# A change to a kernel

A Trainium2 kernel in raw Bass. Each change is traced through the code before it is run; then its result is given, and at the end why.

## The inputs

From the reference program:

~~~python
D_MODEL = 1024
BATCH = 1
SEQ = 512
DEPTH = 1
GRID_W = 64
NA_HEADS = 8
NA_HEAD_DIM = 64
NA_WIDTH = NA_HEADS * NA_HEAD_DIM
NA_WIN_ROWS = 8
NA_WIN_COLS = 16
DIFF_HEADS = 4
DIFF_HEAD_DIM = 64
DIFF_V_DIM = 2 * DIFF_HEAD_DIM
DIFF_QK = DIFF_HEADS * 2 * DIFF_HEAD_DIM
DIFF_WIDTH = DIFF_HEADS * DIFF_V_DIM
MIX_WIDTH = NA_WIDTH + DIFF_WIDTH
IN_WIDTH = 3 * NA_WIDTH + 2 * DIFF_QK + DIFF_WIDTH
IN_SPLITS = (NA_WIDTH, 2 * NA_WIDTH, 3 * NA_WIDTH, 3 * NA_WIDTH + DIFF_QK, 3 * NA_WIDTH + 2 * DIFF_QK)
ATTN_BLOCK = 128
T5_BUCKETS = 32
T5_MAX_DIST = 128
PEER_HEADS = 8
PEER_NKEYS = 128
PEER_N = PEER_NKEYS * PEER_NKEYS
PEER_DKEY = 256
PEER_TOPK = 16
PEER_CHUNK = 128
LN_EPS = 1e-5
DN_ALPHA = (2.0 * DEPTH) ** 0.25
DN_BETA = (8.0 * DEPTH) ** -0.25
NEG_BIG = -1e30
kernel_name = "hybrid_natten_diffattn_peer_encoder"
_drawn_inputs = setup_inputs
def setup_inputs(seed: int = 0) -> dict:
    key = jax.random.key(seed)
    ks = jax.random.split(key, 24)
    nrm = jax.random.normal
    f32 = jnp.float32
    d = D_MODEL
    return {
        "x": nrm(ks[0], (BATCH, SEQ, d), f32),
        "c": nrm(ks[1], (BATCH, d), f32),
        "w_ada": nrm(ks[2], (DEPTH, d, 6 * d), f32) * (0.2 * d ** -0.5),
        "b_ada": nrm(ks[3], (DEPTH, 6 * d), f32) * 0.01,
        "w_in": nrm(ks[4], (DEPTH, d, IN_WIDTH), f32) * d ** -0.5,
        "w_out": nrm(ks[5], (DEPTH, MIX_WIDTH, d), f32) * (MIX_WIDTH ** -0.5 * DN_BETA),
        "na_rpb": nrm(ks[6], (DEPTH, NA_HEADS, 2 * NA_WIN_ROWS - 1, 2 * NA_WIN_COLS - 1), f32) * 0.1,
        "t5_bias": nrm(ks[7], (T5_BUCKETS, DIFF_HEADS), f32) * 0.1,
        "lambda_q1": nrm(ks[8], (DEPTH, DIFF_HEAD_DIM), f32) * 0.1,
        "lambda_k1": nrm(ks[9], (DEPTH, DIFF_HEAD_DIM), f32) * 0.1,
        "lambda_q2": nrm(ks[10], (DEPTH, DIFF_HEAD_DIM), f32) * 0.1,
        "lambda_k2": nrm(ks[11], (DEPTH, DIFF_HEAD_DIM), f32) * 0.1,
        "diff_subln": 1.0 + 0.02 * nrm(ks[12], (DEPTH, DIFF_V_DIM), f32),
        "ln1_g": 1.0 + 0.02 * nrm(ks[13], (DEPTH, d), f32),
        "ln1_b": 0.02 * nrm(ks[14], (DEPTH, d), f32),
        "w_query": nrm(ks[15], (DEPTH, d, PEER_HEADS * PEER_DKEY), f32) * d ** -0.5,
        "sub_keys": nrm(ks[16], (DEPTH, 2, PEER_NKEYS, PEER_DKEY // 2), f32) * (PEER_DKEY // 2) ** -0.5,
        "expert_down": nrm(ks[17], (DEPTH, PEER_N, d), f32) * d ** -0.5,
        "expert_up": nrm(ks[18], (DEPTH, PEER_N, d), f32) * DN_BETA,
        "ln2_g": 1.0 + 0.02 * nrm(ks[19], (DEPTH, d), f32),
        "ln2_b": 0.02 * nrm(ks[20], (DEPTH, d), f32),
    }
def setup_inputs(seed=0):
    import zlib
    import numpy as np
    out = dict(_drawn_inputs(seed))
    spreads = {}
    factors = {'na_rpb': 2.71,
     'lambda_k1': 4.971,
     'lambda_q2': 5.427,
     'diff_subln': 2.797,
     'ln2_g': 2.835,
     'ln2_b': 2.949}
    for name, (base, spread) in spreads.items():
        noise = np.random.default_rng([zlib.crc32(name.encode()), seed]).standard_normal(out[name].shape)
        drawn = base * np.exp(spread * noise) if base else spread * noise
        out[name] = __import__('jax').numpy.asarray(drawn.astype(out[name].dtype))
    for name, factor in factors.items():
        out[name] = (out[name] * factor).astype(out[name].dtype)
    return out
~~~

## The kernel

This version passes the check below. Parts that the changes do not touch are left out, as marked.

~~~python
import math
from contextlib import ExitStack
import numpy as np
import concourse.bass as bass
from concourse import mybir
F32 = mybir.dt.float32
U32 = mybir.dt.uint32
ALU = mybir.AluOpType
ACT = mybir.ActivationFunctionType
AX_X = mybir.AxisListType.X
P = 128
D = 1024
SEQ = 512
TILES = SEQ // P
KB = D // P
HALF = 512
GRID_W = 64
GRID_H = SEQ // GRID_W
NA_HEADS, DH = 8, 64
WIN_ROWS, WIN_COLS = 8, 16
RPB_R, RPB_C = 2 * WIN_ROWS - 1, 2 * WIN_COLS - 1
DIFF_HEADS = 4
T5_BUCKETS, T5_MAX_DIST = 32, 128
PEER_HEADS, NKEYS, TOPK = 8, 128, 16
LN_EPS = 1e-5
ALPHA = 2.0 ** 0.25
LAMBDA_INIT = 0.8 - 0.6 * math.exp(-0.0)
NEG_BIG = -1e30
REMOVED = -3.4e38
T5_SPAN = SEQ + 3 * P
BANKS = 8
WSLOTS = 5
ADA_CHUNKS, IN_CHUNKS = 12, 6
ADA_FIRST = 4
STREAM = [("ada", i) for i in range(ADA_FIRST)]
# ... lines 36 to 38 left out
CHUNKS = len(STREAM)
ATT = [(t, h) for t in range(TILES) for h in range(NA_HEADS + DIFF_HEADS)]
NA_BIAS_SLOT = [0, 1]
T5_SLOT = 2
OUT_SLOT = [3, 4]
QUERY_SLOT = [0, 1, 2, 3]
DOWN_SLOTS, UP_SLOTS = 8, 16
HEADS = TILES * PEER_HEADS
LAG = 4
def maps_of(a):
    return 1 if ATT[a][1] < NA_HEADS else 2
# ... lines 50 to 72 left out
GROUPS = phase_a_groups()
INDEX = {g: i for i, g in enumerate(GROUPS)}
ON_DVE = ("ada", "scores", "values", "out")
def evacuated(g):
    on_dve = GROUPS[g][0] in ON_DVE
    return on_dve, sum((GROUPS[i][0] in ON_DVE) == on_dve for i in range(g + 1))
LAST_PROJ = INDEX[("proj", (STREAM.index(("proj", IN_CHUNKS - 1)), IN_CHUNKS - 1, 3))]
LAST_ADA = INDEX[("ada", (CHUNKS - 1, ADA_CHUNKS - 1, 0))]
EVAC = [evacuated(g) for g in range(len(GROUPS))]
MAPS_BEFORE = [sum(maps_of(b) for b in range(a)) for a in range(len(ATT) + 1)]
DIFFS_BEFORE = [sum(maps_of(b) == 2 for b in range(a)) for a in range(len(ATT) + 1)]
def build(nc, x, c, w_ada, b_ada, w_in, w_out, na_rpb, t5_bias, lambda_q1, lambda_k1, lambda_q2,
# ... lines 85 to 87 left out
    with ctx:
        def sb(name, shape, dt=F32):
            return ctx.enter_context(nc.sbuf_tensor(name, shape, dt))
        def sem(name):
            return ctx.enter_context(nc.semaphore(name))
        x_sb = sb("x_sb", [P, TILES, D])
# ... lines 94 to 96 left out
        key_scores = big[:, at:at + 8192].rearrange("p (h n) -> p h n", h=TILES * PEER_HEADS)
        ln_tmp = big[:, at:at + 2 * D].rearrange("p (a d) -> p a d", a=2)
        region_h = big[:, at + 2 * D:at + 2 * D + KB * SEQ]
        misc = big[:, at + 2 * D + KB * SEQ:at + 2 * D + KB * SEQ + 4096]
        region_qw = big[:, 0:region_q + region_w]
        region_v = sb("region_v", [P, TILES, D])
        mods = sb("mods", [P, 4, D])
        ident = sb("ident", [P, P])
        keys_t = sb("keys_t", [P, 2, NKEYS])
        subln = sb("subln", [P, P])
        expert_idx = sb("expert_idx", [P, TILES * PEER_HEADS * TOPK], U32)
        weights = sb("weights", [P, TILES * PEER_HEADS * TOPK])
        small = sb("small", [P, 64])
        stats = sb("stats", [P, 2, 6])
        h_t = region_h[:, :].rearrange("p (k s) -> p k s", k=KB)
        mixed = region_h[:, :].rearrange("p (t d) -> p t d", t=TILES)
        t5_stage = region_h[:, :].rearrange("p (h j) -> p h j", h=DIFF_HEADS)
        ln2_rows = mods[:, 1:3, :]
# ... lines 115 to 128 left out
        t5_bias_sb = w_flat[T5_SLOT][:, 0:DIFF_HEADS * T5_SPAN].rearrange("p (h j) -> p h j", h=DIFF_HEADS)
        downs = [region_qw[:, i * D:(i + 1) * D] for i in range(4)] + [w_flat[4][:, i * D:(i + 1) * D] for i in range(4)]
        ups = region_qw[:, region_q:region_q + UP_SLOTS * D].rearrange("p (r d) -> p r d", d=D)
        zeros = region_qw[:, 7168:7168 + HALF]
        diag = region_qw[:, 7680:8192].rearrange("p (r m) -> p r m", r=4)
        na_place_sb = mods[0:T5_BUCKETS, :, :].rearrange("p t d -> p (t d)")
        v_sb = region_v
        u_sb = region_v
# ... lines 137 to 145 left out
        best_v = misc[:, 2368:2384]
# ... lines 147 to 149 left out
        found = misc[:, 2656:2688].rearrange("p (a k) -> p a k", a=2)
        best_j = misc[:, 2688:2704].bitcast(U32)
        gate_exps = misc[:, 2816:2848].rearrange("p (r k) -> p r k", r=2)
        gate_arg = misc[:, 2848:2880].rearrange("p (r k) -> p r k", r=2)
        cand = misc[:, 2944:3200]
        match = misc[:, 3200:3712].rearrange("p (a k e) -> p a k e", a=2, k=TOPK)
        iota16 = sb("iota16", [P, TOPK])
        dots = misc[:, 3712:3744].rearrange("p (r k) -> p r k", r=2)
        acts = misc[:, 3744:3776].rearrange("p (r k) -> p r k", r=2)
        slot_w = misc[:, 3776:3808].rearrange("p (r k) -> p r k", r=2)
        gate_sum = misc[:, 3808:3810]
# ... lines 161 to 166 left out
        mean_var = small[:, 34:36]
        var4 = small[:, 36:40]
        rstd4 = small[:, 40:44]
        neg_half = small[:, 44:48]
        neg_lambda = small[:, 48:49]
        lam = small[:, 49:51]
        inv_o = small[:, 51:52]
        row_max = small[:, 52:58]
        lam_in = ln_tmp[:, 0, 0:4 * DH].rearrange("p (a d) -> p a d", a=4)
        bank = [ctx.enter_context(nc.psum_tensor(f"bank{i}", [P, HALF], F32)) for i in range(BANKS)]
        na_scr = nc.dram_tensor("na_scr", [GRID_W * NA_HEADS * RPB_R * GRID_W], F32, kind="Internal")
        t5_scr = nc.dram_tensor("t5_scr", [DIFF_HEADS * P * (D + 1)], F32, kind="Internal")
# ... lines 179 to 185 left out
        act_evac = sem("act_evac")
# ... lines 187 to 208 left out
        max_ready = sem("max_ready")
        ada_summed = sem("ada_summed")
        idx_ready = sem("idx_ready")
        gate_ready = sem("gate_ready")
        pool_paced = sem("pool_paced")
        dve_paced = sem("dve_paced")
        down_idx_copied = sem("down_idx_copied")
        up_idx_copied = sem("up_idx_copied")
        down_in = [sem(f"down_in{i}") for i in range(DOWN_SLOTS)]
        up_in = [sem(f"up_in{i}") for i in range(UP_SLOTS)]
        down_free = sem("down_free")
        up_free = sem("up_free")
        act_done = sem("act_done")
        weight_done = sem("weight_done")
        weight_copied = sem("weight_copied")
        diag_done = sem("diag_done")
        slot_summed = sem("slot_summed")
        zero_set = sem("zero_set")
        tile_summed = sem("tile_summed")
        sum_read = sem("sum_read")
        var2_ready = sem("var2_ready")
        sqrt_done = sem("sqrt_done")
        y_ready = sem("y_ready")
        stored = sem("stored")
# ... lines 233 to 237 left out
        def _(sp):
            sp.dma_start(x_sb[:, :, :], x[0].rearrange("(t p) d -> p t d", p=P)).then_inc(x_in, 16)
            sp.dma_start(c_col, c.rearrange("a (k p) -> p (a k)", p=P), allow_slow_non_contiguous=True).then_inc(tables_in, 16)
            sp.dma_start(na_place_sb, na_place).then_inc(tables_in, 16)
            sp.dma_start(t5_place_sb, t5_place).then_inc(tables_in, 16)
            sp.dma_start(t5_lhs, t5_bias).then_inc(tables_in, 16)
            sp.dma_start(keys_nat, sub_keys[0].rearrange("a n k -> n a k")).then_inc(tables_in, 16)
            sp.wait_ge(ones_set, 1)
            sp.dma_start(rpb_t[0:RPB_C, :], na_rpb[0].rearrange("h r c -> c (h r)"), allow_slow_non_contiguous=True).then_inc(rpb_in, 16)
            for i, v in enumerate((lambda_q1, lambda_k1, lambda_q2, lambda_k2)):
                sp.dma_start(lam_in[:, i, :], v[0].partition_broadcast(P)).then_inc(rows_in, 16)
# ... lines 249 to 251 left out
            def chunk_used(n):
                kind, i = STREAM[n]
                if kind == "ada":
                    sp.wait_ge(ada_summed, i + 1)
                else:
                    sp.wait_ge(pe_group, INDEX[("proj", (n, i, 3))] + 1)
            def load_chunk(n):
                kind, i = STREAM[n]
                src = (w_ada if kind == "ada" else w_in)[0, :, i * HALF:(i + 1) * HALF]
                if n >= WSLOTS:
                    chunk_used(n - WSLOTS)
                sp.dma_start(w_slot[n % WSLOTS], src.rearrange("(k p) n -> p k n", p=P))\
                  .then_inc(w_in_slot[n % WSLOTS], 16)
# ... lines 265 to 279 left out
            def load_na_bias(t):
                for half in range(2):
                    r = 2 * t + half
                    sp.dma_start(w_flat[NA_BIAS_SLOT[t % 2]][64 * half:64 * half + 64, :].rearrange("p (h s) -> p h s", h=NA_HEADS),
                                 bass.AP(na_scr, (WIN_ROWS - 1 - r) * GRID_W,
                                         [[NA_HEADS * RPB_R * GRID_W, GRID_W], [RPB_R * GRID_W, NA_HEADS],
                                          [1, SEQ]])).then_inc(na_bias_in[t % 2], 16)
# ... lines 287 to 323 left out
        def _(pool):
            steps = [0]
            def link(ins):
                steps[0] += 1
                ins.then_inc(pool_step, 1)
                pool.wait_ge(pool_step, steps[0])
            nc.gpsimd.memset(rpb_t, 1.0).then_inc(ones_set, 1)
            link(nc.gpsimd.memset(ident[:, :], 0.0))
            nc.gpsimd.affine_select(out=ident[:, :], in_=ident[:, :], compare_op=ALU.not_equal, fill=1.0,
                                    base=0, pattern=[[-1, P]], channel_multiplier=1).then_inc(consts, 1)
            nc.gpsimd.iota(iota16[:, :], [[1, TOPK]], base=0, channel_multiplier=0,
                           allow_small_or_imprecise_dtypes=True).then_inc(consts, 1)
            link(nc.gpsimd.memset(neg_half, -0.5))
            n = 0
            for width in [1] * TILES + [DIFF_HEADS] * TILES + [1] * (2 * TILES):
                pool.wait_ge(var_ready, n + 1)
                link(nc.gpsimd.tensor_scalar(var4[:, 0:width], var4[:, 0:width], LN_EPS, None, ALU.add))
                nc.gpsimd.tensor_tensor(rstd4[:, 0:width], var4[:, 0:width], neg_half[:, 0:width],
                                        ALU.pow).then_inc(rstd_ready, 1)
                n += 1
            def gather_downs(head, k):
                pool.wait_ge(idx_ready, head + 1)
                nc.gpsimd.tensor_copy(cur_idx[:, k, :], expert_idx[:, bass.ds(head * TOPK, TOPK)])\
                  .then_inc(down_idx_copied, 1)
                pool.wait_ge(down_idx_copied, head + 1)
                for j in range(TOPK):
                    if j % 4 == 0:
                        pool.wait_ge(down_free, head * TOPK + j + 4)
                        pool.sem_inc(pool_paced, 1)
                    nc.gpsimd.indirect_dma_start(
                        downs[j % DOWN_SLOTS], None, expert_down[0],
                        bass.IndirectOffsetOnAxis(cur_idx[:, k, j:j + 1], 0)).then_inc(down_in[j % DOWN_SLOTS], 16)
            def gather_ups(head, k):
                nc.gpsimd.tensor_copy(cur_idx[:, 2 + k, :], expert_idx[:, bass.ds(head * TOPK, TOPK)])\
                  .then_inc(up_idx_copied, 1)
                pool.wait_ge(up_idx_copied, head + 1)
                for j in range(TOPK):
                    if j % 4 == 0:
                        pool.wait_ge(up_free, head * TOPK + j + 4)
                        pool.sem_inc(pool_paced, 1)
                    nc.gpsimd.indirect_dma_start(
                        ups[:, j, :], None, expert_up[0],
                        bass.IndirectOffsetOnAxis(cur_idx[:, 2 + k, j:j + 1], 0)).then_inc(up_in[j], 16)
            with pool.Fori(0, LAG // 2) as pair:
                for k in range(2):
                    gather_downs(pair * 2 + k, k)
            with pool.Fori(0, (HEADS - LAG) // 2) as pair:
                for k in range(2):
                    gather_downs(pair * 2 + k + LAG, k)
                    gather_ups(pair * 2 + k, k)
            with pool.Fori((HEADS - LAG) // 2, HEADS // 2) as pair:
                for k in range(2):
                    gather_ups(pair * 2 + k, k)
        @block.tensor
        def _(pe):
            def product(ps, pairs):
                last = None
                for i, (a, b) in enumerate(pairs):
                    last = nc.tensor.matmul(ps, a, b, start=(i == 0), stop=(i == len(pairs) - 1))
                return last
# ... lines 384 to 386 left out
            for g, (kind, args) in enumerate(GROUPS):
# ... lines 388 to 461 left out
                elif kind == "u_t":
                    t, s = args
                    pe.wait_ge(u_ready, t + 1)
                    for i in range(4):
                        k = 4 * s + i
                        last = nc.tensor.transpose(ps[:, i * P:(i + 1) * P], u_sb[:, t, k * P:(k + 1) * P], ident[:, :])
                elif kind == "query":
                    t, b = args
                    slot = QUERY_SLOT[b]
                    if b == 0:
                        pe.wait_ge(act_evac, EVAC[INDEX[("u_t", (t, 1))]][1])
                    if t == 0:
                        pe.wait_ge(w_in_slot[slot], 16 * 5)
                    for i in range(4):
                        last = product(ps[:, i * P:(i + 1) * P],
                                       [(w_slot[slot][:, k, i * P:(i + 1) * P], u_t[:, k, :]) for k in range(KB)])
                elif kind == "key_scores":
                    t, b = args
                    pe.wait_ge(act_evac, EVAC[INDEX[("query", (t, b))]][1])
                    for i in range(4):
                        last = nc.tensor.matmul(ps[:, i * P:(i + 1) * P], query_t[:, 4 * b + i, :],
                                                keys_t[:, i % 2, :], start=True, stop=True)
                last.then_inc(pe_group, 1)
            pe.wait_ge(pe_group, len(GROUPS))
            pe.sem_inc(up_free, UP_SLOTS)
            pe.wait_ge(zero_set, 1)
            pe.wait_ge(act_evac, EVAC[-1][1])
            with pe.Fori(0, TILES) as t:
                pe.wait_ge(sum_read, t + 1)
                for s in range(2):
                    nc.tensor.matmul(bank[s][:, :], zeros[:, 0:P], zeros, start=True, stop=False)
                with pe.Fori(0, PEER_HEADS // 2) as pair:
                    for k in range(2):
                        for j in range(TOPK):
                            at = (t * (PEER_HEADS // 2) + pair) * 2 * TOPK + k * TOPK + j
                            pe.wait_ge(diag_done, at + 1)
                            pe.wait_ge(up_in[j], ((t * (PEER_HEADS // 2) + pair) * 2 + k + 1) * 16)
                            for s in range(2):
                                last = nc.tensor.matmul(bank[s][:, :], diag[:, j % 4, :],
# ... lines 501 to 503 left out
                for s in range(2):
                    last = nc.tensor.matmul(bank[s][:, :], zeros[:, 0:P], zeros, start=False, stop=True)
                last.then_inc(tile_summed, 1)
        @block.scalar
        def _(act):
            act.wait_ge(tables_in, 80)
            nc.scalar.activation(c_exp, c_col, ACT.Exp, scale=-1.0).then_inc(c_exp_done, 1)
            act.wait_ge(lam_sum, 2)
            nc.scalar.activation(lam, lam, ACT.Exp).then_inc(lam_exp, 1)
            for g, (kind, args) in enumerate(GROUPS):
                ps = bank[g % BANKS]
# ... lines 515 to 541 left out
                elif kind == "proj":
                    _, which, b = args
                    if (which, b) == (0, 0):
                        act.wait_ge(na_written, 16)
                    if which % 3 == 2:
                        dst = v_sb[:, b, (which // 3) * HALF:(which // 3 + 1) * HALF]
# ... lines 548 to 563 left out
                elif kind == "key_scores":
                    t, b = args
                    at = t * PEER_HEADS + 2 * b
                    if (t, b) == (0, 0):
                        act.wait_ge(u_ready, TILES)
                    dst = key_scores[:, at:at + 2, :].rearrange("p h n -> p (h n)")
                nc.scalar.activation(dst, ps if kind in ("keys_t", "na_table", "h_t") else ps[:, :], ACT.Copy, scale=scale).then_inc(act_evac, 1)
            def front(head, k):
                act.wait_ge(gate_ready, head + 1)
                nc.scalar.activation(gate_exps[:, k, :], gate_arg[:, k, :], ACT.Exp,
                                     accum_out=gate_sum[:, k:k + 1]).then_inc(act_done, 1)
                act.wait_ge(down_free, (head + 1) * TOPK + DOWN_SLOTS)
                nc.scalar.activation(acts[:, k, :], dots[:, k, :], ACT.Gelu).then_inc(act_done, 1)
            def diagonals(head, k):
                act.wait_ge(weight_done, head + 1)
                nc.scalar.activation(slot_w[:, k, :], weights[:, bass.ds(head * TOPK, TOPK)], ACT.Copy)\
                  .then_inc(weight_copied, 1)
                act.wait_ge(weight_copied, head + 1)
                for j in range(TOPK):
                    act.wait_ge(up_free, head * TOPK + j + UP_SLOTS - 4 + 1)
                    nc.scalar.activation(diag[:, j % 4, :], ident[:, :], ACT.Copy,
                                         scale=slot_w[:, k, j:j + 1]).then_inc(diag_done, 1)
            def finish_tile(t):
                act.wait_ge(var2_ready, t + 1)
                nc.scalar.activation(rstd4[:, 0:1], mean_var[:, 1:2], ACT.Sqrt, bias=var4[:, 0:1]).then_inc(sqrt_done, 1)
            with act.Fori(0, LAG // 2) as pair:
                for k in range(2):
                    front(pair * 2 + k, k)
            with act.Fori(0, TILES - 1) as t:
                with act.Fori(0, PEER_HEADS // 2) as pair:
                    for k in range(2):
                        head = t * PEER_HEADS + pair * 2 + k
                        front(head + LAG, k)
                        diagonals(head, k)
                finish_tile(t)
            with act.Fori((HEADS - PEER_HEADS) // 2, (HEADS - LAG) // 2) as pair:
                for k in range(2):
                    front(pair * 2 + k + LAG, k)
                    diagonals(pair * 2 + k, k)
            with act.Fori((HEADS - LAG) // 2, HEADS // 2) as pair:
                for k in range(2):
                    diagonals(pair * 2 + k, k)
            finish_tile(TILES - 1)
        @block.vector
        def _(dve):
            v = nc.vector
            steps = [0]
            norms = [0]
            def link(ins):
                steps[0] += 1
                ins.then_inc(dve_step, 1)
                dve.wait_ge(dve_step, steps[0])
            def statistics(src):
                for s in range(2):
                    last = v.bn_stats(stats[:, s, :], src[:, s * HALF:(s + 1) * HALF])
                link(last)
                link(v.bn_aggr(mean_var, stats[:, :, :]))
            def rsqrt_var(width):
                norms[0] += 1
                dve.wait_ge(rstd_ready, norms[0])
            def normalise(dst, src):
                statistics(src)
                v.tensor_copy(var4[:, 0:1], mean_var[:, 1:2]).then_inc(var_ready, 1)
                rsqrt_var(1)
                link(v.tensor_scalar(dst, src, mean_var[:, 0:1], rstd4[:, 0:1], ALU.subtract, ALU.mult))
            v.memset(ones, 1.0)
            dve.wait_ge(tables_in, 80)
            v.tensor_copy(t5_rep, t5_lhs.unsqueeze(2).to_broadcast([T5_BUCKETS, DIFF_HEADS, P])).then_inc(c_ready, 2)
            dve.wait_ge(c_exp_done, 1)
            link(v.tensor_scalar_add(c_exp, c_exp, 1.0))
# ... lines 634 to 750 left out
            def step(base, ins):
                local[0] += 1
                ins.then_inc(dve_step, 1)
                dve.wait_ge(dve_step, base + local[0])
            def step_alone(base, ins):
                step(base, ins)
                dve.sem_inc(dve_paced, 1)
            def choose_head(base, at):
                local[0] = 0
                step_alone(base, v.tensor_copy(head_scores, key_scores_of(at)))
                for a in range(2):
                    s = head_scores[:, a, :]
                    step_alone(base, v.max(top_v[:, a, 0:8], s))
                    step_alone(base, v.max_index(top_i[:, a, 0:8], top_v[:, a, 0:8], s))
                    step_alone(base, v.match_replace(s, top_v[:, a, 0:8], s, REMOVED))
                    step_alone(base, v.max(top_v[:, a, 8:16], s))
                    step_alone(base, v.max_index(top_i[:, a, 8:16], top_v[:, a, 8:16], s))
                step_alone(base, v.tensor_tensor(cand.rearrange("p (i j) -> p i j", i=TOPK),
                                           top_v[:, 0, :].unsqueeze(2).to_broadcast([P, TOPK, TOPK]),
                                           top_v[:, 1, :].unsqueeze(1).to_broadcast([P, TOPK, TOPK]), ALU.add))
                step_alone(base, v.max(best_v[:, 0:8], cand))
                step_alone(base, v.max_index(best_j[:, 0:8], best_v[:, 0:8], cand))
                step_alone(base, v.match_replace(cand, best_v[:, 0:8], cand, REMOVED))
                step_alone(base, v.max(best_v[:, 8:16], cand))
                step_alone(base, v.max_index(best_j[:, 8:16], best_v[:, 8:16], cand))
                v.tensor_scalar(best_ju[:, 0, :], best_j, 4, None, ALU.logical_shift_right)
                v.tensor_scalar(best_ju[:, 1, :], best_j, 15, None, ALU.bitwise_and)
                step(base, v.tensor_copy(top_if, top_i))
                step(base, v.tensor_copy(best_jf, best_ju))
                step(base, v.tensor_tensor(match.rearrange("p a k e -> p (a k) e"),
                                           best_jf.rearrange("p a k -> p (a k)").unsqueeze(2)
                                           .to_broadcast([P, 2 * TOPK, TOPK]),
                                           iota16[:, :].unsqueeze(1).to_broadcast([P, 2 * TOPK, TOPK]), ALU.is_equal))
                step(base, v.tensor_tensor(match, match, top_if.unsqueeze(2).to_broadcast([P, 2, TOPK, TOPK]), ALU.mult))
                step(base, v.tensor_reduce(found, match, AX_X, ALU.add))
                v.scalar_tensor_tensor(out=expert_idx[:, at * TOPK:(at + 1) * TOPK] if isinstance(at, int)
                                       else expert_idx[:, bass.ds(at * TOPK, TOPK)],
                                       in0=found[:, 0, :], scalar=float(NKEYS), in1=found[:, 1, :],
                                       op0=ALU.mult, op1=ALU.add).then_inc(idx_ready, 1)
            def key_scores_of(at):
                return key_scores[:, bass.ds(at, 1), :].rearrange("p h (a n) -> p (h a) n", a=2)
            def choose(head, k, base):
                choose_head(base, head)
                step(base, v.tensor_tensor(gate_arg[:, k, :], best_v, best_v[:, 0:1].to_broadcast([P, TOPK]),
                                           ALU.subtract))
                dve.sem_inc(gate_ready, 1)
                assert local[0] == CHOOSE_STEPS
            def dots_and_weights(pair, tile, base, choose_last=True):
                u_row = u_sb[:, tile, :] if isinstance(tile, int) else \
                    u_sb[:, bass.ds(tile, 1), :].rearrange("p a d -> p (a d)")
                v.tensor_copy(u_cur, u_row).then_inc(dve_step, 1)
                dve.wait_ge(dve_step, base + 1)
                dve.sem_inc(dve_paced, 1)
                base = base + 1
                for k in range(2):
                    head = pair * 2 + k
                    for j in range(TOPK):
                        slot = j % DOWN_SLOTS
                        dve.wait_ge(down_in[slot], (head * 2 + j // DOWN_SLOTS + 1) * 16)
                        v.tensor_tensor_reduce(out=downs[slot], in0=downs[slot], in1=u_cur, scale=1.0,
                                               scalar=0.0, op0=ALU.mult, op1=ALU.add,
                                               accum_out=dots[:, k, j:j + 1]).then_inc(down_free, 1)
                    if k == 0 or choose_last:
                        choose(head + 1, 1 - k, base)
                        base = base + CHOOSE_STEPS
                    dve.wait_ge(act_done, (head + 1) * 2)
                    local[0] = 0
                    step(base, v.reciprocal(gate_sum[:, k:k + 1], gate_sum[:, k:k + 1]))
                    base = base + 1
                    v.scalar_tensor_tensor(out=weights[:, head * TOPK:(head + 1) * TOPK] if isinstance(head, int)
                                           else weights[:, bass.ds(head * TOPK, TOPK)], in0=gate_exps[:, k, :],
                                           scalar=gate_sum[:, k:k + 1], in1=acts[:, k, :],
                                           op0=ALU.mult, op1=ALU.mult).then_inc(weight_done, 1)
            dve.wait_ge(consts, 2)
            dve.wait_ge(act_evac, EVAC[INDEX[("key_scores", (0, 0))]][1])
            v.memset(zeros, 0.0).then_inc(zero_set, 1)
            v.memset(var4[:, 0:1], LN_EPS)
            dve.sem_inc(sum_read, 1)
            dve.sem_inc(down_free, DOWN_SLOTS)
            first = steps[0]
            choose(0, 0, first)
            dve.wait_ge(act_evac, EVAC[INDEX[("key_scores", (0, 3))]][1])
            def finish_tile(t, base):
                local[0] = 0
                y = ln_tmp[:, 0, :]
                dve.wait_ge(tile_summed, t + 1)
                for s in range(2):
                    last = v.tensor_tensor(y[:, s * HALF:(s + 1) * HALF], bank[s][:, :],
                                           mods[:, 3, s * HALF:(s + 1) * HALF], ALU.mult)
                last.then_inc(sum_read, 1)
                dve.wait_ge(sum_read, t + 2)
                step(base, v.scalar_tensor_tensor(out=y, in0=x_sb[:, bass.ds(t, 1), :].rearrange("p a d -> p (a d)"),
                                                  scalar=ALPHA, in1=y, op0=ALU.mult, op1=ALU.add))
                for s in range(2):
                    last = v.bn_stats(stats[:, s, :], y[:, s * HALF:(s + 1) * HALF])
                step(base, last)
                dve.sem_inc(dve_paced, 1)
                v.bn_aggr(mean_var, stats[:, :, :]).then_inc(var2_ready, 1)
                dve.wait_ge(sqrt_done, t + 1)
                step(base, v.reciprocal(rstd4[:, 1:2], rstd4[:, 0:1]))
                step(base, v.tensor_scalar(y, y, mean_var[:, 0:1], rstd4[:, 1:2], ALU.subtract, ALU.mult))
                step(base, v.tensor_tensor(y, y, ln2_rows[:, 0, :], ALU.mult))
                assert local[0] == NORM_STEPS
                dve.wait_ge(y_free, t + 1)
                v.tensor_tensor(ln_tmp[:, 1, :], y, ln2_rows[:, 1, :], ALU.add).then_inc(y_ready, 1)
            first += CHOOSE_STEPS
            with dve.Fori(0, LAG // 2) as pair:
                dots_and_weights(pair, 0, first + pair * PAIR_STEPS)
            first += LAG // 2 * PAIR_STEPS
            dve.wait_ge(ln2_in, 32)
            dve.wait_ge(act_evac, EVAC[INDEX[("key_scores", (TILES - 1, 3))]][1])
            pairs = PEER_HEADS // 2
            with dve.Fori(0, TILES - 1) as t:
                base = first + t * TILE_STEPS
                with dve.Fori(0, (PEER_HEADS - LAG) // 2) as pair:
                    dots_and_weights(t * pairs + pair + LAG // 2, t, base + pair * PAIR_STEPS)
                base = base + (PEER_HEADS - LAG) // 2 * PAIR_STEPS
                with dve.Fori(0, LAG // 2) as pair:
                    dots_and_weights((t + 1) * pairs + pair, t + 1, base + pair * PAIR_STEPS)
                finish_tile(t, base + LAG // 2 * PAIR_STEPS)
            first += (TILES - 1) * TILE_STEPS
            with dve.Fori(0, (PEER_HEADS - LAG) // 2 - 1) as pair:
                dots_and_weights(pair + (TILES - 1) * pairs + LAG // 2, TILES - 1, first + pair * PAIR_STEPS)
            first += ((PEER_HEADS - LAG) // 2 - 1) * PAIR_STEPS
            dots_and_weights(HEADS // 2 - 1, TILES - 1, first, choose_last=False)
            finish_tile(TILES - 1, first + PAIR_STEPS - CHOOSE_STEPS)
CHOOSE_STEPS, NORM_STEPS = 23, 5
PAIR_STEPS = 1 + 2 * (CHOOSE_STEPS + 1)
TILE_STEPS = PEER_HEADS // 2 * PAIR_STEPS + NORM_STEPS
def finish_maps(v, dve, link, a, row_inv, row_sum, exp_done, neg_lambda, probs, diff_done):
    lo = (a % 3) * 2
    n = maps_of(a)
    dve.wait_ge(exp_done, MAPS_BEFORE[a + 1])
    link(v.reciprocal(row_inv[:, lo:lo + n], row_sum[:, lo:lo + n]))
    if n == 2:
        link(v.tensor_tensor(row_inv[:, lo + 1:lo + 2], row_inv[:, lo + 1:lo + 2], neg_lambda, ALU.mult))
        link(v.tensor_scalar(probs[:, a % 3, 1, :], probs[:, a % 3, 1, :], row_inv[:, lo + 1:lo + 2], None, ALU.mult))
        v.scalar_tensor_tensor(out=probs[:, a % 3, 0, :], in0=probs[:, a % 3, 0, :], scalar=row_inv[:, lo:lo + 1],
                               in1=probs[:, a % 3, 1, :], op0=ALU.mult, op1=ALU.add).then_inc(diff_done, 1)
def na_placement():
    col = np.arange(GRID_W)
    start = np.clip(col - WIN_COLS // 2, 0, GRID_W - WIN_COLS)
    valid = (col[None] >= start[:, None]) & (col[None] < start[:, None] + WIN_COLS)
    off = np.clip(col[None] - col[:, None], -(WIN_COLS - 1), WIN_COLS - 1) + WIN_COLS - 1
    place = np.zeros((T5_BUCKETS, GRID_W, GRID_W), np.float32)
    for o in range(RPB_C):
        place[o] = (off == o) & valid
    place[RPB_C] = np.where(valid, 0.0, NEG_BIG)
    return place.reshape(T5_BUCKETS, GRID_W * GRID_W)
def t5_placement():
    rel = np.arange(D) - (SEQ - 1)
    half = T5_BUCKETS // 2
    exact = half // 2
    n = np.abs(rel)
    far = np.maximum(n, 1).astype(np.float32)
    large = exact + (np.log(far / np.float32(exact)) / np.float32(math.log(T5_MAX_DIST / exact))
                     * np.float32(half - exact)).astype(np.int32)
    bucket = np.where(rel > 0, half, 0) + np.where(n < exact, n, np.minimum(large, half - 1))
    return (bucket[None] == np.arange(T5_BUCKETS)[:, None]).astype(np.float32)
_INS = ["x", "c", "w_ada", "b_ada", "w_in", "w_out", "na_rpb", "t5_bias", "lambda_q1", "lambda_k1",
        "lambda_q2", "lambda_k2", "diff_subln", "ln1_g", "ln1_b", "w_query", "sub_keys", "expert_down",
        "expert_up", "ln2_g", "ln2_b"]
def kernel(**inputs):
# ... lines 914 to 920 left out
    for name, a in given.items():
        arrays[f"in_{name}"] = a
        args.append(nc.dram_tensor(f"in_{name}", a.shape, mybir.dt.from_np(a.dtype), kind="ExternalInput").ap())
    args.append(nc.dram_tensor("out_x", (1, SEQ, D), F32, kind="ExternalOutput").ap())
# ... lines 925 to 928 left out
~~~

## The check

Each version is built for the chip and then run in the instruction-level simulator with its race detector on. The run must end, and the outputs must be finite and agree with the reference within bounds. A version can fail by a data race, a semaphore race, a deadlock, NaN or inf, wrong values, a read of memory that it has not written, or a refusal by the build. The simulator fills memory that was never written with NaN and refuses most reads of bytes that still belong to an earlier tile.

## Change 1, to the kernel above

~~~diff
--- before.py
+++ after.py
@@ -105,7 +105,6 @@
         keys_t = sb("keys_t", [P, 2, NKEYS])
         subln = sb("subln", [P, P])
         expert_idx = sb("expert_idx", [P, TILES * PEER_HEADS * TOPK], U32)
-        weights = sb("weights", [P, TILES * PEER_HEADS * TOPK])
         small = sb("small", [P, 64])
         stats = sb("stats", [P, 2, 6])
         h_t = region_h[:, :].rearrange("p (k s) -> p k s", k=KB)
@@ -129,8 +128,10 @@
         t5_bias_sb = w_flat[T5_SLOT][:, 0:DIFF_HEADS * T5_SPAN].rearrange("p (h j) -> p h j", h=DIFF_HEADS)
         downs = [region_qw[:, i * D:(i + 1) * D] for i in range(4)] + [w_flat[4][:, i * D:(i + 1) * D] for i in range(4)]
         ups = region_qw[:, region_q:region_q + UP_SLOTS * D].rearrange("p (r d) -> p r d", d=D)
-        zeros = region_qw[:, 7168:7168 + HALF]
-        diag = region_qw[:, 7680:8192].rearrange("p (r m) -> p r m", r=4)
+        zeros = region_qw[:, 4096:4096 + HALF]
+        diag = region_qw[:, 4608:5120].rearrange("p (r m) -> p r m", r=4)
+        gate_arg = region_qw[:, 7168:7680]
+        weights = dots_all = region_qw[:, 7680:8192]
         na_place_sb = mods[0:T5_BUCKETS, :, :].rearrange("p t d -> p (t d)")
         v_sb = region_v
         u_sb = region_v
@@ -150,7 +151,6 @@
         found = misc[:, 2656:2688].rearrange("p (a k) -> p a k", a=2)
         best_j = misc[:, 2688:2704].bitcast(U32)
         gate_exps = misc[:, 2816:2848].rearrange("p (r k) -> p r k", r=2)
-        gate_arg = misc[:, 2848:2880].rearrange("p (r k) -> p r k", r=2)
         cand = misc[:, 2944:3200]
         match = misc[:, 3200:3712].rearrange("p (a k e) -> p a k e", a=2, k=TOPK)
         iota16 = sb("iota16", [P, TOPK])
@@ -172,6 +172,7 @@
         lam = small[:, 49:51]
         inv_o = small[:, 51:52]
         row_max = small[:, 52:58]
+        sums = ln_tmp[:, 0, :]
         lam_in = ln_tmp[:, 0, 0:4 * DH].rearrange("p (a d) -> p a d", a=4)
         bank = [ctx.enter_context(nc.psum_tensor(f"bank{i}", [P, HALF], F32)) for i in range(BANKS)]
         na_scr = nc.dram_tensor("na_scr", [GRID_W * NA_HEADS * RPB_R * GRID_W], F32, kind="Internal")
@@ -209,7 +210,6 @@
         max_ready = sem("max_ready")
         ada_summed = sem("ada_summed")
         idx_ready = sem("idx_ready")
-        gate_ready = sem("gate_ready")
         pool_paced = sem("pool_paced")
         dve_paced = sem("dve_paced")
         down_idx_copied = sem("down_idx_copied")
@@ -218,6 +218,7 @@
         up_in = [sem(f"up_in{i}") for i in range(UP_SLOTS)]
         down_free = sem("down_free")
         up_free = sem("up_free")
+        dots_done = sem("dots_done")
         act_done = sem("act_done")
         weight_done = sem("weight_done")
         weight_copied = sem("weight_copied")
@@ -226,6 +227,7 @@
         zero_set = sem("zero_set")
         tile_summed = sem("tile_summed")
         sum_read = sem("sum_read")
+        sums_free = sem("sums_free")
         var2_ready = sem("var2_ready")
         sqrt_done = sem("sqrt_done")
         y_ready = sem("y_ready")
@@ -485,9 +487,8 @@
             pe.wait_ge(pe_group, len(GROUPS))
             pe.sem_inc(up_free, UP_SLOTS)
             pe.wait_ge(zero_set, 1)
-            pe.wait_ge(act_evac, EVAC[-1][1])
             with pe.Fori(0, TILES) as t:
-                pe.wait_ge(sum_read, t + 1)
+                pe.wait_ge(sum_read, t * 2 + 2)
                 for s in range(2):
                     nc.tensor.matmul(bank[s][:, :], zeros[:, 0:P], zeros, start=True, stop=False)
                 with pe.Fori(0, PEER_HEADS // 2) as pair:
@@ -569,11 +570,11 @@
                     dst = key_scores[:, at:at + 2, :].rearrange("p h n -> p (h n)")
                 nc.scalar.activation(dst, ps if kind in ("keys_t", "na_table", "h_t") else ps[:, :], ACT.Copy, scale=scale).then_inc(act_evac, 1)
             def front(head, k):
-                act.wait_ge(gate_ready, head + 1)
-                nc.scalar.activation(gate_exps[:, k, :], gate_arg[:, k, :], ACT.Exp,
+                act.wait_ge(dots_done, head + 1)
+                nc.scalar.activation(gate_exps[:, k, :], gate_arg[:, bass.ds(head * TOPK, TOPK)], ACT.Exp,
                                      accum_out=gate_sum[:, k:k + 1]).then_inc(act_done, 1)
-                act.wait_ge(down_free, (head + 1) * TOPK + DOWN_SLOTS)
-                nc.scalar.activation(acts[:, k, :], dots[:, k, :], ACT.Gelu).then_inc(act_done, 1)
+                nc.scalar.activation(acts[:, k, :], dots_all[:, bass.ds(head * TOPK, TOPK)], ACT.Gelu)\
+                  .then_inc(act_done, 1)
             def diagonals(head, k):
                 act.wait_ge(weight_done, head + 1)
                 nc.scalar.activation(slot_w[:, k, :], weights[:, bass.ds(head * TOPK, TOPK)], ACT.Copy)\
@@ -583,27 +584,33 @@
                     act.wait_ge(up_free, head * TOPK + j + UP_SLOTS - 4 + 1)
                     nc.scalar.activation(diag[:, j % 4, :], ident[:, :], ACT.Copy,
                                          scale=slot_w[:, k, j:j + 1]).then_inc(diag_done, 1)
-            def finish_tile(t):
+            def take_sums(t):
+                act.wait_ge(sums_free, t + 1)
+                act.wait_ge(tile_summed, t + 1)
+                for s in range(2):
+                    nc.scalar.activation(sums[:, s * HALF:(s + 1) * HALF], bank[s][:, :], ACT.Copy).then_inc(sum_read, 1)
+            def deviation(t):
                 act.wait_ge(var2_ready, t + 1)
                 nc.scalar.activation(rstd4[:, 0:1], mean_var[:, 1:2], ACT.Sqrt, bias=var4[:, 0:1]).then_inc(sqrt_done, 1)
-            with act.Fori(0, LAG // 2) as pair:
+            def weigh(pair):
                 for k in range(2):
                     front(pair * 2 + k, k)
+                    diagonals(pair * 2 + k, k)
+            nc.scalar.activation(zeros.rearrange("p (a m) -> p a m", a=4), ident[:, :].unsqueeze(1)
+                                 .to_broadcast([P, 4, P]), ACT.Copy, scale=0.0).then_inc(zero_set, 1)
+            act.sem_inc(sum_read, 2)
+            pairs = PEER_HEADS // 2
+            weigh(0)
             with act.Fori(0, TILES - 1) as t:
-                with act.Fori(0, PEER_HEADS // 2) as pair:
-                    for k in range(2):
-                        head = t * PEER_HEADS + pair * 2 + k
-                        front(head + LAG, k)
-                        diagonals(head, k)
-                finish_tile(t)
-            with act.Fori((HEADS - PEER_HEADS) // 2, (HEADS - LAG) // 2) as pair:
-                for k in range(2):
-                    front(pair * 2 + k + LAG, k)
-                    diagonals(pair * 2 + k, k)
-            with act.Fori((HEADS - LAG) // 2, HEADS // 2) as pair:
-                for k in range(2):
-                    diagonals(pair * 2 + k, k)
-            finish_tile(TILES - 1)
+                with act.Fori(1, pairs) as pair:
+                    weigh(t * pairs + pair)
+                take_sums(t)
+                weigh(t * pairs + pairs)
+                deviation(t)
+            with act.Fori((TILES - 1) * pairs + 1, TILES * pairs) as pair:
+                weigh(pair)
+            take_sums(TILES - 1)
+            deviation(TILES - 1)
         @block.vector
         def _(dve):
             v = nc.vector
@@ -789,13 +796,21 @@
                                        op0=ALU.mult, op1=ALU.add).then_inc(idx_ready, 1)
             def key_scores_of(at):
                 return key_scores[:, bass.ds(at, 1), :].rearrange("p h (a n) -> p (h a) n", a=2)
-            def choose(head, k, base):
+            def choose(head, base):
                 choose_head(base, head)
-                step(base, v.tensor_tensor(gate_arg[:, k, :], best_v, best_v[:, 0:1].to_broadcast([P, TOPK]),
+                step(base, v.tensor_tensor(at_head(gate_arg, head), best_v, best_v[:, 0:1].to_broadcast([P, TOPK]),
                                            ALU.subtract))
-                dve.sem_inc(gate_ready, 1)
                 assert local[0] == CHOOSE_STEPS
-            def dots_and_weights(pair, tile, base, choose_last=True):
+            def at_head(a, head):
+                return a[:, head * TOPK:(head + 1) * TOPK] if isinstance(head, int) else a[:, bass.ds(head * TOPK, TOPK)]
+            def weigh(head, k, base):
+                dve.wait_ge(act_done, (head + 1) * 2)
+                local[0] = 0
+                step(base, v.reciprocal(gate_sum[:, k:k + 1], gate_sum[:, k:k + 1]))
+                v.scalar_tensor_tensor(out=at_head(weights, head), in0=gate_exps[:, k, :],
+                                       scalar=gate_sum[:, k:k + 1], in1=acts[:, k, :],
+                                       op0=ALU.mult, op1=ALU.mult).then_inc(weight_done, 1)
+            def heads(pair, tile, base, weighs=True, choose_last=True):
                 u_row = u_sb[:, tile, :] if isinstance(tile, int) else \
                     u_sb[:, bass.ds(tile, 1), :].rearrange("p a d -> p (a d)")
                 v.tensor_copy(u_cur, u_row).then_inc(dve_step, 1)
@@ -810,73 +825,78 @@
                         v.tensor_tensor_reduce(out=downs[slot], in0=downs[slot], in1=u_cur, scale=1.0,
                                                scalar=0.0, op0=ALU.mult, op1=ALU.add,
                                                accum_out=dots[:, k, j:j + 1]).then_inc(down_free, 1)
+                    dve.wait_ge(down_free, (head + 1) * TOPK + DOWN_SLOTS)
+                    v.tensor_copy(at_head(dots_all, head), dots[:, k, :]).then_inc(dots_done, 1)
+                    if weighs:
+                        weigh(head - LAG, k, base)
+                        base = base + 1
                     if k == 0 or choose_last:
-                        choose(head + 1, 1 - k, base)
+                        choose(head + 1, base)
                         base = base + CHOOSE_STEPS
-                    dve.wait_ge(act_done, (head + 1) * 2)
-                    local[0] = 0
-                    step(base, v.reciprocal(gate_sum[:, k:k + 1], gate_sum[:, k:k + 1]))
-                    base = base + 1
-                    v.scalar_tensor_tensor(out=weights[:, head * TOPK:(head + 1) * TOPK] if isinstance(head, int)
-                                           else weights[:, bass.ds(head * TOPK, TOPK)], in0=gate_exps[:, k, :],
-                                           scalar=gate_sum[:, k:k + 1], in1=acts[:, k, :],
-                                           op0=ALU.mult, op1=ALU.mult).then_inc(weight_done, 1)
             dve.wait_ge(consts, 2)
             dve.wait_ge(act_evac, EVAC[INDEX[("key_scores", (0, 0))]][1])
-            v.memset(zeros, 0.0).then_inc(zero_set, 1)
             v.memset(var4[:, 0:1], LN_EPS)
             dve.sem_inc(sum_read, 1)
             dve.sem_inc(down_free, DOWN_SLOTS)
             first = steps[0]
-            choose(0, 0, first)
+            choose(0, first)
             dve.wait_ge(act_evac, EVAC[INDEX[("key_scores", (0, 3))]][1])
-            def finish_tile(t, base):
+            def residual(t, base):
                 local[0] = 0
-                y = ln_tmp[:, 0, :]
-                dve.wait_ge(tile_summed, t + 1)
+                dve.wait_ge(sum_read, t * 2 + 4)
+                step(base, v.tensor_tensor(sums, sums, mods[:, 3, :], ALU.mult))
+                step(base, v.scalar_tensor_tensor(out=sums, in0=x_sb[:, t, :] if isinstance(t, int) else
+                                                  x_sb[:, bass.ds(t, 1), :].rearrange("p a d -> p (a d)"),
+                                                  scalar=ALPHA, in1=sums, op0=ALU.mult, op1=ALU.add))
                 for s in range(2):
-                    last = v.tensor_tensor(y[:, s * HALF:(s + 1) * HALF], bank[s][:, :],
-                                           mods[:, 3, s * HALF:(s + 1) * HALF], ALU.mult)
-                last.then_inc(sum_read, 1)
-                dve.wait_ge(sum_read, t + 2)
-                step(base, v.scalar_tensor_tensor(out=y, in0=x_sb[:, bass.ds(t, 1), :].rearrange("p a d -> p (a d)"),
-                                                  scalar=ALPHA, in1=y, op0=ALU.mult, op1=ALU.add))
-                for s in range(2):
-                    last = v.bn_stats(stats[:, s, :], y[:, s * HALF:(s + 1) * HALF])
+                    last = v.bn_stats(stats[:, s, :], sums[:, s * HALF:(s + 1) * HALF])
                 step(base, last)
                 dve.sem_inc(dve_paced, 1)
                 v.bn_aggr(mean_var, stats[:, :, :]).then_inc(var2_ready, 1)
+                assert local[0] == RESIDUAL_STEPS
+            def finish(t, base):
+                local[0] = 0
                 dve.wait_ge(sqrt_done, t + 1)
                 step(base, v.reciprocal(rstd4[:, 1:2], rstd4[:, 0:1]))
-                step(base, v.tensor_scalar(y, y, mean_var[:, 0:1], rstd4[:, 1:2], ALU.subtract, ALU.mult))
-                step(base, v.tensor_tensor(y, y, ln2_rows[:, 0, :], ALU.mult))
+                step(base, v.tensor_scalar(sums, sums, mean_var[:, 0:1], rstd4[:, 1:2], ALU.subtract, ALU.mult))
+                step(base, v.tensor_tensor(sums, sums, ln2_rows[:, 0, :], ALU.mult))
                 assert local[0] == NORM_STEPS
                 dve.wait_ge(y_free, t + 1)
-                v.tensor_tensor(ln_tmp[:, 1, :], y, ln2_rows[:, 1, :], ALU.add).then_inc(y_ready, 1)
+                v.tensor_tensor(ln_tmp[:, 1, :], sums, ln2_rows[:, 1, :], ALU.add).then_inc(y_ready, 1)
+                dve.wait_ge(y_ready, t + 1)
+                dve.sem_inc(sums_free, 1)
+            def round_of(t, base, last):
+                pairs = PEER_HEADS // 2
+                with dve.Fori(0, pairs - 1) as pair:
+                    heads((t + 1) * pairs + pair, t + 1, base + pair * PAIR_STEPS)
+                base = base + (pairs - 1) * PAIR_STEPS
+                residual(t, base)
+                base = base + RESIDUAL_STEPS
+                heads((t + 1) * pairs + pairs - 1, t + 1, base, choose_last=not last)
+                finish(t, base + PAIR_STEPS - (CHOOSE_STEPS if last else 0))
             first += CHOOSE_STEPS
             with dve.Fori(0, LAG // 2) as pair:
-                dots_and_weights(pair, 0, first + pair * PAIR_STEPS)
-            first += LAG // 2 * PAIR_STEPS
+                heads(pair, 0, first + pair * (PAIR_STEPS - 2), weighs=False)
+            first += LAG // 2 * (PAIR_STEPS - 2)
+            dve.wait_ge(act_evac, EVAC[INDEX[("key_scores", (TILES - 1, 3))]][1])
+            with dve.Fori(0, (PEER_HEADS - LAG) // 2) as pair:
+                heads(pair + LAG // 2, 0, first + pair * PAIR_STEPS)
+            first += (PEER_HEADS - LAG) // 2 * PAIR_STEPS
+            dve.sem_inc(sums_free, 1)
             dve.wait_ge(ln2_in, 32)
-            dve.wait_ge(act_evac, EVAC[INDEX[("key_scores", (TILES - 1, 3))]][1])
-            pairs = PEER_HEADS // 2
-            with dve.Fori(0, TILES - 1) as t:
-                base = first + t * TILE_STEPS
-                with dve.Fori(0, (PEER_HEADS - LAG) // 2) as pair:
-                    dots_and_weights(t * pairs + pair + LAG // 2, t, base + pair * PAIR_STEPS)
-                base = base + (PEER_HEADS - LAG) // 2 * PAIR_STEPS
-                with dve.Fori(0, LAG // 2) as pair:
-                    dots_and_weights((t + 1) * pairs + pair, t + 1, base + pair * PAIR_STEPS)
-                finish_tile(t, base + LAG // 2 * PAIR_STEPS)
-            first += (TILES - 1) * TILE_STEPS
-            with dve.Fori(0, (PEER_HEADS - LAG) // 2 - 1) as pair:
-                dots_and_weights(pair + (TILES - 1) * pairs + LAG // 2, TILES - 1, first + pair * PAIR_STEPS)
-            first += ((PEER_HEADS - LAG) // 2 - 1) * PAIR_STEPS
-            dots_and_weights(HEADS // 2 - 1, TILES - 1, first, choose_last=False)
-            finish_tile(TILES - 1, first + PAIR_STEPS - CHOOSE_STEPS)
-CHOOSE_STEPS, NORM_STEPS = 23, 5
+            with dve.Fori(0, TILES - 2) as t:
+                round_of(t, first + t * ROUND_STEPS, False)
+            first += (TILES - 2) * ROUND_STEPS
+            round_of(TILES - 2, first, True)
+            first += ROUND_STEPS - CHOOSE_STEPS
+            with dve.Fori(0, LAG // 2) as pair:
+                for k in range(2):
+                    weigh(pair * 2 + k + HEADS - LAG, k, first + pair * 2 + k)
+            residual(TILES - 1, first + LAG)
+            finish(TILES - 1, first + LAG + RESIDUAL_STEPS)
+CHOOSE_STEPS, RESIDUAL_STEPS, NORM_STEPS = 23, 3, 3
 PAIR_STEPS = 1 + 2 * (CHOOSE_STEPS + 1)
-TILE_STEPS = PEER_HEADS // 2 * PAIR_STEPS + NORM_STEPS
+ROUND_STEPS = PEER_HEADS // 2 * PAIR_STEPS + RESIDUAL_STEPS + NORM_STEPS
 def finish_maps(v, dve, link, a, row_inv, row_sum, exp_done, neg_lambda, probs, diff_done):
     lo = (a % 3) * 2
     n = maps_of(a)
~~~

### Trace

1. The hunks, in order.
- Buffers: `weights` loses its own tensor. `zeros` moves to `region_qw[:, 4096:4608]` and `diag` to 4608:5120. `gate_arg` takes 7168:7680, and `weights = dots_all` takes 7680:8192. The `misc` form of `gate_arg` goes. `sums` names `ln_tmp[:, 0, :]`.
- Semaphores: `gate_ready` goes; `dots_done` and `sums_free` come.
- PE: the wait on `act_evac` goes, and the wait on `sum_read` becomes `t * 2 + 2`.
- ACT: `front` waits `dots_done`. New are `take_sums` (banks 0 and 1 to `sums`), `deviation`, `weigh`, the `zeros` write and `sem_inc(sum_read, 2)`.
- DVE, `choose` to `heads`: `gate_arg` is indexed by head, `weigh` runs LAG heads behind, and dots are copied to `dots_all`.
- DVE, prologue and rounds: the `zeros` memset goes; `residual`, `finish` and `round_of` are new; the step constants change.

2. Do the moved buffers land on live bytes? `downs` uses columns 0:4096 and the new names use 4096:5120 and 7168:8192. The definitions of `u_t`, `query_t` and `region_q` are left out. `zeros` is written by ACT after its whole group loop. By then it has evacuated the last `key_scores`, whose matmul follows every query matmul on PE, and the Trainium skill states that matmuls complete in program order. Any `u_t` or `query_t` bytes there are therefore dead. The old memset of 7168:7680 came after the (0,0) evacuation, the same point as the first `gate_arg` write. For 7680:8192, DVE's first write now follows `key_scores` (0,3), and its layout owner is among the left-out lines, so no fault can be shown there.

3. Is `zeros` a legal operand and is it zero? Input `ident[:, :].unsqueeze(1).to_broadcast([P, 4, P])` has 512 elements per partition, the output is viewed as 4 x 128, and the scale is 0.0. `ident` is finite, having been filled by pool, so 0 results. It closes.

4. The `weights`/`dots_all` alias, head 0: DVE waits `down_free` 16 + 8 = 24, copies the dots and raises `dots_done` to 1. ACT runs Exp and Gelu, so `act_done` is 2. DVE at head 4 calls `weigh(0)`, waits for 2, then overwrites the slice. Gelu has already read it. For head 31, the tail's `weigh` waits for 64, which `front(31)` supplies.

5. Does ACT reuse `gate_exps[:, k]` too early? `front(2)` overwrites slot 0 after `diagonals(0)`, which waited `weight_done` 1, set by DVE's last read of that slot. It closes, and `acts` likewise.

6. Step counts. `heads` with weighing does 1 copy + 2 x (1 + 23) = 49 = `PAIR_STEPS`. Without weighing it does 47 = `PAIR_STEPS - 2`. `residual` links three (multiply, residual add, `bn_stats`), and `finish` three. The last round subtracts 23, and the tail has four `weigh` steps = `LAG`. All agree.

7. Can the new lag deadlock? ACT's `diagonals(0)` needs `weight_done` 1, given at DVE head 4. `gather_downs(4)` is issued before `gather_ups(0)`, and `idx_ready` 5 comes from `choose` at head 3. For `take_sums(0)`, `sums_free` gets 1 after tile 0's eight heads. ACT then runs the next pair only after `take_sums`, while `residual` precedes DVE's last pair of the round. No cycle appears.

8. Now `sum_read`, increment by increment. ACT: `act.sem_inc(sum_read, 2)`, then `+1` per half in `take_sums`. DVE: the context line `dve.sem_inc(sum_read, 1)` still stands beside `dve.sem_inc(down_free, DOWN_SLOTS)`. It was the old start credit. The start total is therefore 3, while the new waits are `t * 2 + 2` on PE and `t * 2 + 4` on DVE, which fit a start of 2.

9. Is the DVE credit ordered with PE's first wait, `sum_read >= 2`? DVE issues it after `key_scores` (0,0). PE reaches its wait after `zero_set` 1, which is now raised by ACT, not DVE. The remaining ACT evacuations depend on PE groups and no printed line makes them wait for that DVE increment. In the old code `sum_read` was raised by DVE alone. Now two engines increment it with no order between them, and PE may pass at 2 from ACT with DVE's 1 landing before or after. An increment is unordered with a wait.

10. What does the extra credit do later? After `take_sums(0)` writes half 0, `sum_read` is 3 + 1 = 4. `residual(0)` waits for 0 * 2 + 4 = 4 and reads all 1024 columns of `sums`, in place, while ACT is still writing columns 512:1024. PE for t = 1 also waits for 4, and may start its matmul on bank 1 while ACT reads bank 1. For t = 2 PE waits for 6, again reached by the first half of tile 1: 5 + 1. At t = 3, `residual` waits for 10, reached after half 0 of the last tile. Every tile passes one half early. This is a data race on `sums`, and a bank collision is possible on bank 1; the Trainium skill says such a collision is not arbitrated.

11. PE's dropped `act_evac` wait: `zero_set` comes from an ACT instruction behind all evacuations, and the Trainium skill calls ACT's queue strict FIFO, so banks 0 and 1 are evacuated first. `deviation` reads `var4`, set by DVE before `var2_ready`. Both close.

12. Weighing: the leftover `dve.sem_inc(sum_read, 1)` is the fault. It is met first at PE's tile-0 wait, as two engines' unordered increments of one semaphore. The data race on `sums` follows at the end of tile 0 and is certain in the counts. A semaphore race is expected as the first report, with the data race as the near alternative should the detector accept the harmless first threshold.

Verdict before the run: it fails with a semaphore race (chance of passing: 4 in 100).

### Result

The version failed with a data race.

~~~text
PsumBankConflict: PSUM bank conflict (core 0): PE WRITE(bank1) and the earlier Activation READ(bank1) both use PSUM bank 1, partitions 0-31, and nothing orders them: the earlier instruction is Activation instruction #366 and engine PE is only synchronized with Activation instructions through #365.
Prior Instruction I-3648 : ACT Activation out=[dt.float32@big_set+29184:[[38912, 128], [1, 512]]] in=[dt.float32@bank1_set:[[512, 128], [1, 512]], 0, 1, 0] func=ActivationFunctionType.Copy  update:S[sum_read]++1
Current Instruction I-2728 :  PE Matmult out=[dt.float32@bank1_set:[[512, 128], [1, 512]]] in=[dt.float32@big_set+4096:[[38912, 128], [1, 512]], dt.float32@big_set+4096:[[38912, 128], [1, 128]]] start_tensor_calc=True stop_tensor_calc=False tile_size=(128, 128) tile_position=(0, 0) 
~~~

## Trying a fix

Step 10 found it: the leftover `dve.sem_inc(sum_read, 1)` makes 3 + 1 = 4. PE's tile-1 wait counts Activation #365, the bank 0 copy, but not #366, I-3648, which reads bank1 under I-2728's write. Only that credit must go.

~~~diff
--- before.py
+++ after.py
@@ -837,5 +837,4 @@
             dve.wait_ge(act_evac, EVAC[INDEX[("key_scores", (0, 0))]][1])
             v.memset(var4[:, 0:1], LN_EPS)
-            dve.sem_inc(sum_read, 1)
             dve.sem_inc(down_free, DOWN_SLOTS)
             first = steps[0]
~~~

Only ACT now raises `sum_read`: 2 at the start and 2 per tile. PE's 2, 4, 6, 8 and DVE's 4, 6, 8, 10 each need both copies of a tile, so bank 1 and `sums` are read whole. Later copies wait for `tile_summed` and `sums_free`, so no early credit appears. The remaining risk is a hidden fault in later rounds or in the tail, where the lag and the shared slices have not yet run. Chance of passing: 89 in 100.

The patched version passed the check.

The run confirms that dropping the leftover credit cures the fault, with no order beyond what the change meant; it shows nothing of a chip, where the patched version was not run. It gives up only PE's early start during the bank 1 copy and DVE's early start on `sums` in the last tile, and both were faults. The forecast's "each need both copies of a tile" is false for PE's 2: the start credit from ACT alone meets it.

## Why change 1 failed

A start credit belongs to the count that the waits were written for. In the original kernel only DVE raised `sum_read`: its credit plus one increment per tile, given after both halves, matched `t + 1`.

A chip would be exposed too: the Trainium skill's PSUM page says that such a collision is not arbitrated, raises an error and mostly gives the reader wrong data.

The trace in hindsight. Step 12 went wrong, and step 10 in part. Step 12 forecast "a semaphore race" as "the first report". It assumed, without support, that the checker objects to two engines incrementing a semaphore at PE's tile-0 wait. The run got past that wait and reported the bank conflict, and the patched version passed.

Step 10's count was the firmer ground, but it put the race on `sums` first and made the bank only "possible". At t = 0 the `sums` race does not exist. Before `residual(0)`, DVE's `weigh(8)` waits for `act_done` 18, which `front(8)` gives behind both halves of `take_sums(0)` in ACT's queue. The same holds at t = 1 and 2, so step 12's race "at the end of tile 0" is false too.

Only `residual(TILES - 1)`, at t = 3, has no such wait before it. PE has none before its zero matmuls at tiles 1 to 3, so the bank conflict comes first. The patched version has neither the extra credit nor the `sums` race.

To carry over. When a change moves a counting semaphore's increments to another engine and finer steps, recount the starting credits left by the old owner against each new threshold. If a threshold is met one increment early, forecast the memory conflict it exposes ahead of a mere mix of incrementing engines.
